# A change to a kernel

A Trainium2 kernel in raw Bass. Each change is traced through the code before it is run; then its result is given, and at the end why.

## The inputs

From the reference program:

~~~python
D_MODEL = 1024
BATCH = 1
SEQ = 256
DEPTH = 2
ATTN_HEADS = 8
ATTN_HEAD_DIM = 64
ATTN_V_DIM = 2 * ATTN_HEAD_DIM
ATTN_WIDTH = ATTN_HEADS * ATTN_V_DIM
Q_BLOCK = 128
NUM_BUCKETS = 32
MAX_DISTANCE = 128
SSM_INNER = 2 * D_MODEL
SSM_HEAD_DIM = 64
SSM_HEADS = SSM_INNER // SSM_HEAD_DIM
SSM_GROUPS = 4
SSM_STATE = 128
SSM_CONV = 5
SSM_CHUNK = 128
SSM_CONV_CH = SSM_INNER + 2 * SSM_GROUPS * SSM_STATE
MOE_GROUPS = 4
MOE_EXPERTS_PER_GROUP = 8
MOE_EXPERTS = MOE_GROUPS * MOE_EXPERTS_PER_GROUP
MOE_TOPK = 2
MOE_FF = 512
MOE_BLOCK = 128
Q_COLS = ATTN_HEADS * 2 * ATTN_HEAD_DIM
K_COLS = ATTN_HEADS * 2 * ATTN_HEAD_DIM
V_COLS = ATTN_WIDTH
Z_COLS = SSM_INNER
XBC_COLS = SSM_CONV_CH
DT_COLS = 2 * SSM_HEADS
GATE_COLS = D_MODEL
SPLITS = list(np.cumsum([Q_COLS, K_COLS, V_COLS, Z_COLS, XBC_COLS, DT_COLS, GATE_COLS]))
IN_COLS = Q_COLS + K_COLS + V_COLS + Z_COLS + XBC_COLS + DT_COLS + 2 * GATE_COLS
RMS_EPS = 1e-6
_drawn_inputs = setup_inputs
def setup_inputs(seed: int = 0) -> dict:
    key = jax.random.key(seed)
    ks = jax.random.split(key, 26)
    f32 = jnp.float32
    L = DEPTH
    def nrm(k, shape, scale):
        return jax.random.normal(k, shape, f32) * scale
    dt0 = jnp.exp(jax.random.uniform(ks[9], (L, 2, SSM_HEADS), f32, math.log(1e-3), math.log(1e-1)))
    return {
        "x": nrm(ks[0], (BATCH, SEQ, D_MODEL), 1.0),
        "norm1_g": 1.0 + nrm(ks[1], (L, D_MODEL), 0.02),
        "w_in": nrm(ks[2], (L, D_MODEL, IN_COLS), D_MODEL ** -0.5),
        "qk_norm_g": 1.0 + nrm(ks[3], (L, 2, ATTN_HEAD_DIM), 0.02),
        "lambda_qk": nrm(ks[4], (L, 4, ATTN_HEAD_DIM), 0.1),
        "attn_head_norm_g": 1.0 + nrm(ks[5], (L, ATTN_V_DIM), 0.02),
        "rel_bias": nrm(ks[6], (NUM_BUCKETS, ATTN_HEADS), 0.5),
        "conv_w": nrm(ks[7], (L, SSM_CONV, SSM_CONV_CH), SSM_CONV ** -0.5),
        "conv_b": nrm(ks[8], (L, SSM_CONV_CH), 0.02),
        "dt_bias": dt0 + jnp.log(-jnp.expm1(-dt0)),
        "a_log": jnp.log(jax.random.uniform(ks[10], (L, 2, SSM_HEADS), f32, 1.0, 16.0)),
        "d_skip": 1.0 + nrm(ks[11], (L, SSM_HEADS), 0.1),
        "ssm_norm_g": 1.0 + nrm(ks[12], (L, SSM_INNER), 0.02),
        "w_attn_out": nrm(ks[13], (L, ATTN_WIDTH, D_MODEL), ATTN_WIDTH ** -0.5),
        "w_ssm_out": nrm(ks[14], (L, SSM_INNER, D_MODEL), SSM_INNER ** -0.5),
        "w_out": nrm(ks[15], (L, D_MODEL, D_MODEL), D_MODEL ** -0.5),
        "norm2_g": 1.0 + nrm(ks[16], (L, D_MODEL), 0.02),
        "w_router_group": nrm(ks[17], (L, D_MODEL, MOE_GROUPS), D_MODEL ** -0.5),
        "b_router_group": nrm(ks[18], (L, MOE_GROUPS), 0.01),
        "w_router_expert": nrm(ks[19], (L, D_MODEL, MOE_EXPERTS), D_MODEL ** -0.5),
        "b_router_expert": nrm(ks[20], (L, MOE_EXPERTS), 0.01),
        "w_exp_gate": nrm(ks[21], (L, MOE_EXPERTS, D_MODEL, MOE_FF), D_MODEL ** -0.5),
        "w_exp_up": nrm(ks[22], (L, MOE_EXPERTS, D_MODEL, MOE_FF), D_MODEL ** -0.5),
        "w_exp_down": nrm(ks[23], (L, MOE_EXPERTS, MOE_FF, D_MODEL), MOE_FF ** -0.5),
    }
def setup_inputs(seed=0):
    import zlib
    import numpy as np
    out = dict(_drawn_inputs(seed))
    spreads = {}
    factors = {'b_router_group': 3.927}
    for name, (base, spread) in spreads.items():
        noise = np.random.default_rng([zlib.crc32(name.encode()), seed]).standard_normal(out[name].shape)
        drawn = base * np.exp(spread * noise) if base else spread * noise
        out[name] = jnp.asarray(drawn.astype(out[name].dtype))
    for name, factor in factors.items():
        out[name] = (out[name] * factor).astype(out[name].dtype)
    return out
~~~

## The kernel

This version passes the check below. Parts that the changes do not touch are left out, as marked.

~~~python
from contextlib import ExitStack
import numpy as np
import concourse.bass as bass
from concourse import mybir
F32 = mybir.dt.float32
F32R = mybir.dt.float32r
BF16 = mybir.dt.bfloat16
I32 = mybir.dt.int32
ALU = mybir.AluOpType
ACT = mybir.ActivationFunctionType
AX = mybir.AxisListType.X
P = 128
D = 1024
DEPTH = 2
TT = 2
KD = D // P
COLS = 512
HEADS, HD = 8, 64
# ... lines 19 to 22 left out
EXPERTS, GROUPS, PER_GROUP, FF = 32, 4, 8, 512
CAP = 64
PAIRS = PER_GROUP // 2
ALL_PAIRS = EXPERTS // 2
# ... lines 27 to 37 left out
SHARED = 5 * SSM_HEADS + GROUPS + EXPERTS + 4 * HD
SLOTS = 10
RING = 3
ORDER = (7, 3, 6, 4, 5, 8, 1, 2, 0, 9)
BLOCKS = 28
# ... lines 43 to 46 left out
HIGHS = 4
SLOT = KD * COLS
XBC0 = 3 * D + INNER
DT0 = XBC0 + INNER + 2 * SSM_GROUPS * STATE
GA0 = DT0 + 2 * SSM_HEADS
GM0 = GA0 + D
XT = INNER // P
# ... lines 54 to 59 left out
def feed(i):
    return [(name, b, k) for name, b, lo, hi in FEED for k in range(CHUNKS) if lo + k * (hi - lo) // CHUNKS == i]
# ... lines 62 to 70 left out
def bucket_onehot():
    width = 2 * TT * P
    oh = np.zeros((BUCKETS, width), np.float32)
# ... lines 74 to 83 stand in the diff
    f = [(("hT", k), 4 + k % 4) for k in range(KD)]
    for b in range(PB):
        f += [(("p", b, t), (2 * b + t) % 4) for t in range(TT)]
# ... lines 87 to 101 left out
    for i in range(ATT + 2):
# ... lines 103 to 105 left out
        if i < ATT:
            f += [(("D", j, q), 4), (("sc", i), 6)]
# ... lines 108 to 115 left out
        for name, _, k in feed(i):
            if k == CHUNKS - 1:
                f += [((name, 0, t), 2 * t) for t in range(TT)]
        if q == 0 and i < ATT:
            f.append((("st", j), 3))
# ... lines 121 to 184 left out
    for key, bank in fills:
# ... lines 186 to 192 left out
CHUNK_USE, CHUNKS_COUNTED = chunk_use()
class Phase:
    def __init__(self, layer, unit=None, group=None):
        self.layer, self.unit, self.group = layer, unit, group
# ... lines 197 to 199 left out
class Signal:
    def __init__(self, sem, mixer, unit, step=1, credit=0):
        self.sem, self.mixer, self.unit, self.step, self.credit = sem, mixer, unit, step, credit
    def at(self, ph, k):
        v = k * self.step + self.credit
        if ph.unit is not None:
            return self.sem, v + ph.unit * (self.unit * self.step)
        return self.sem, v + ph.layer * (self.mixer * self.step)
    def up(self, ph):
        ph.made[self] = ph.made.get(self, 0) + 1
        return self.sem, self.step
    def made(self, ph):
        return self.at(ph, ph.made[self])
def encoder(nc, x, columns, shared, w_router, w_dt, w_mix, rel_bias, w_exp_gate, w_exp_up, w_exp_down, out):
# ... lines 214 to 217 left out
    with ExitStack() as ctx:
        def sb(name, shape, dt=F32):
            return ctx.enter_context(nc.sbuf_tensor(name, shape, dt))
        def sig(name, mixer, unit, step=1, credit=0):
            return Signal(ctx.enter_context(nc.semaphore(name)), mixer, unit, step, credit)
# ... lines 223 to 234 left out
        def view(at, *shape, dt=F32):
            n = int(np.prod(shape))
            views[0] += 1
            v = nc.alloc_sbuf_tensor_at(f"view{views[0]}", [P, n], dt, offset=at_bytes + 4 * at)[:, :]
            if len(shape) == 2:
                return v.rearrange("p (a b) -> p a b", b=shape[1])
            if len(shape) == 3:
                return v.rearrange("p (a b c) -> p a b c", b=shape[1], c=shape[2])
            if len(shape) == 4:
                return v.rearrange("p (a b c d) -> p a b c d", b=shape[1], c=shape[2], d=shape[3])
            return v
# ... lines 246 to 248 left out
        X = view(region(2 * D), TT, D)
        r_xn = region(2 * D)
        r_q, r_k, r_v, r_x = region(2 * D), region(2 * D), region(2 * D), region(4 * D)
        r_cbt, r_rt = region(UNITS_SCAN * P), region(8 * TT * EXPERTS)
        r_lm = [region(4 * P) for _ in range(2)]
        slot_at += [r_q, r_v + D]
        slot8 = [view(a, KD, COLS) for a in slot_at]
        slot4 = [view(a, FF // P, D) for a in slot_at]
# ... lines 257 to 260 left out
        BCT = view(slot_at[5], BC, TT * P)
# ... lines 262 to 271 left out
        S = view(r_q, TT, PER_GROUP * CAP, dt=F32R)
        XNl = view(r_xn, TT, D, dt=F32R)
        Sg = view(r_q + 1024, TT, PER_GROUP * CAP)
        yeh, yel = (view(r_v + i * 2 * COLS, 2, COLS, dt=F32R) for i in range(2))
        Xtok = view(r_x, TT, INNER)
        ymTh, ymTl = (view(r, XT, TT * P, dt=F32R) for r in (r_x, slot_at[5]))
        rowT = view(r_x + 3 * D, KD, TT * P)
        xgT = view(r_x, KD, PER_GROUP * CAP)
        xgT1 = view(r_x + 3 * D, KD, HALF)
        yh, yl = (view(r_v + i * COLS, COLS, dt=F32R) for i in range(2))
        yh_end, yl_end = (view(r_x + 3 * D + i * COLS, COLS, dt=F32R) for i in range(2))
        BT = view(r_bt, HEADS, 384)
        r_w = region(2 * D)
        XNh = view(r_w, TT, D, dt=F32R)
        mgTh, mgTl = (view(r, KD, TT * P, dt=F32R) for r in (r_xn, r_w))
        sq = view(r_w, 2 * D)
# ... lines 288 to 292 left out
        ga0, gm0 = (view(r_g + i * 1024, TT, COLS) for i in range(2))
        sga, sgm = ([view(r + n * 1024, TT, COLS) for n in range(2)] for r in (r_v, r_w))
        junk = view(r_q, 2 * D)
        cbt = view(r_cbt, UNITS_SCAN, P)
        high2 = view(r_cbt, HIGHS, COLS, dt=F32R)
        M = view(r_m, GH, P)
        Lms = [view(r, 4 * P) for r in r_lm]
        dtwh, dtwl = (view(r, KD, 2 * SSM_HEADS, dt=F32R) for r in r_lm)
# ... lines 301 to 304 left out
        S2 = [view(r, TT, HALF, dt=F32R) for r in (r_dtm, r_rt)]
        assert top[0] == WORDS
        stb = sb("stb", [P, COLS])
# ... lines 308 to 314 stand in the diff
        identb = sb("identb", [P, P], BF16)
        pick = sb("pick", [3 * SSM_HEADS, SSM_HEADS], BF16)
        tri = sb("tri", [P, 2, P])
# ... lines 318 to 321 left out
        dec = sb("dec", [P, EXPERTS])
        maskh = sb("maskh", [P, TT, EXPERTS], BF16)
# ... lines 324 to 334 left out
        o_lq = o_rb + GROUPS + EXPERTS
        bc_dt, bc_al, bc_d, bc_rb = (bc[:, a:b] for a, b in ((0, o_al), (o_al, o_d), (o_d, o_rb), (o_rb, o_lq)))
        bc_lq = bc[:, o_lq:].rearrange("p (a b) -> p a b", b=HD)
        st = sb("stat", [P, 96])
# ... lines 339 to 344 left out
        rt = view(r_rt, 8 * TT * EXPERTS).rearrange("p (a t e) -> p a t e", t=TT, e=EXPERTS)
        Xd = view(r_rt, COLS)
# ... lines 347 to 351 left out
        rk = sb("rk", [P, TT, EXPERTS])
        gw = sb("gw", [P, TT, EXPERTS])
        sb_logit = sb("logit", [P, TT, LOGITS + PADS])
        l40 = sb("in_group", [P, TT, EXPERTS + PADS])
# ... lines 356 to 358 left out
        found_e = view(r_rt + 64, TT, EXPERTS + PADS)
# ... lines 360 to 363 left out
        drained = [sig(f"drained{b}", MIX_FILLS[b], 0, credit=1) for b in range(8)]
        ring_loads = [len(range(s, BLOCKS, RING)) - (s == 0) if s < RING else 0 for s in range(SLOTS)]
        first_loaded = [sig(f"first_loaded{i}", 1, 0, step=16) for i in range(QUARTERS)]
# ... lines 367 to 375 stand in the diff
        over_drained = list(zip(*(in_layers(f"over_drained{b}", 0, UNIT_FILLS[b], credit=1) for b in range(8))))
        over_loaded = list(zip(*(in_layers(f"over_loaded{s}", 0, PAIRS, step=16) for s in range(6))))
# ... lines 378 to 381 left out
        high_ready = sig("high_ready", BLOCKS * CHUNKS, 0)
        low_ready = sig("low_ready", BLOCKS * CHUNKS, 0)
        chunk_used = sig("chunk_used", CHUNKS_COUNTED, 0)
        tile_high = sig("tile_high", 2 * KD + HEADS + XT, 0)
        xnh_ready = sig("xnh_ready", 1, 0)
        xnl_ready = sig("xnl_ready", TT, 0)
# ... lines 388 to 394 stand in the diff
        u_ready = sig("u_ready", CT, 0)
        soft = sig("soft", 5, 0)
# ... lines 397 to 400 left out
        dtw_in = sig("dtw_in", 1, 0, step=16)
# ... lines 402 to 424 left out
        yeh_ready = sig("yeh_ready", 2 * ALL_PAIRS, 0)
        bt_in = sig("bt_in", 1, 0, step=16)
# ... lines 427 to 439 left out
        def drains(ph):
            return drained if ph.unit is None else over_drained[ph.layer]
# ... lines 442 to 446 left out
        def full(ph, *key):
            bank, n = ph.plan(key)
            return fills(ph)[bank].at(ph, n)
# ... lines 450 to 455 left out
        def drain(ph, *key):
            bank, _ = ph.plan(key)
            return drains(ph)[bank].up(ph)
        def out_of(ph, *key):
            bank, n = ph.plan(key)
            return drains(ph)[bank].at(ph, n)
        def expert_block(j, kind, e):
            n = 6 * j + 2 * kind + e
            return n, ORDER[n % SLOTS]
        def here(ph, j, kind, e):
            n, slot = expert_block(j, kind, e)
            return loaded[slot].at(ph, ring_loads[slot] + sum(parts_of(m) for m in range(n % SLOTS, n + 1, SLOTS)))
        def all_passed(eng, of, ph):
            for b in range(8):
                eng.wait_ge(*of[b].at(ph, of[b].mixer if ph.unit is None else of[b].unit))
            eng.sem_inc(s_anchor, 1)
        def bank(ph, *key):
            return PS[:, ph.plan(key)[0], :]
# ... lines 474 to 481 left out
        def chunk_free(ph, chunk):
            use = CHUNK_USE[chunk - HIGHS]
            return chunk_used.at(ph, use) if isinstance(use, int) else full(ph, *use)
        def ds(i, n):
            return bass.ds(i, n) if not isinstance(i, int) else slice(i, i + n)
        def check_made(ph, signals):
            for name, s in signals.items():
                want = s.mixer if ph.unit is None else s.unit
                assert ph.made.get(s, 0) == want, (name, ph.made.get(s, 0), want)
        block = ctx.enter_context(nc.Block())
        @block.sync
        def _(sp):
            for t in range(TT):
                sp.dma_start(X[:, t, :], x.rearrange("b (t p) d -> p (b t) d", p=P)[:, t, :]).then_inc(s_x[t], 16)
            sp.dma_start(rel[:, :], rel_bias).then_inc(s_rel, 16)
            sp.dma_start(oh.rearrange("p a b -> p (a b)"), onehot_dram).then_inc(s_rel, 16)
            def channel_vectors(l, ph):
                sp.dma_start(vcols[l][:, :], columns[ds(l, 1)].rearrange("a p c -> p (a c)")
                             ).then_inc(*columns_in.up(ph))
            def vectors(l, ph):
                def lr(a):
                    return a[ds(l, 1)]
                for dst, src in (
                    (bc[:, :], lr(shared).to_broadcast([P, SHARED])),
                    (wr[:, :, :].rearrange("p k c -> p (k c)"), lr(w_router).rearrange("a p c -> p (a c)")),
                ):
                    sp.dma_start(dst, src).then_inc(*small_in.up(ph))
            def step_weights(l, ph):
                def lr(a):
                    return a[ds(l, 1)]
                sp.dma_start(dtw[:, :, :].rearrange("p k c -> p (k c)"), lr(w_dt).rearrange("a p c -> p (a c)")
                             ).then_inc(*dtw_in.up(ph))
            def layer(l, last):
                ph = Phase(l)
                def lr(a):
                    return a[ds(l, 1)]
                blocks = [w_mix[ds(l * BLOCKS + b, 1)].rearrange("a p f -> p (a f)") for b in range(BLOCKS)]
                def load(j, kind, e):
# ... lines 520 to 534 stand in the diff
                    slot, cols = ORDER[n % SLOTS], slice(lo * COLS, hi * COLS)
                    src = (w_exp_gate, w_exp_up, w_exp_down)[n % 6 // 2][ds(l * EXPERTS + 2 * (n // 6) + n % 2, 1)]
                    to = (slot4 if n % 6 // 2 == 2 else slot8)[slot]
                    sp.dma_start(to.rearrange("p k f -> p (k f)")[:, cols], src.rearrange("a p f -> p (a f)")[:, cols]
                                 ).then_inc(*(signal or loaded[slot]).up(ph))
                def used(n):
                    j, kind = n // 6, n % 6 // 2
                    return full(ph, *(("g", j), ("u", j), ("y2", j, 1))[kind])
                if l:
                    sp.wait_ge(*filled[4].at(ph, -1))
                for part in range(QUARTERS):
                    cols = slice(part * SLOT // QUARTERS, (part + 1) * SLOT // QUARTERS)
                    sp.dma_start(slot8[0].rearrange("p k c -> p (k c)")[:, cols], blocks[0][:, cols]
                                 ).then_inc(*first_loaded[part].up(ph))
                for i, src in enumerate(blocks):
# ... lines 550 to 558 left out
                    sp.dma_start(slot8[i % RING].rearrange("p k c -> p (k c)"), src).then_inc(*loaded[i % RING].up(ph))
# ... lines 560 to 562 left out
                    if l and i == RING - 1:
                        sp.wait_ge(*full(Phase(l - 1), "s", ALL_PAIRS - 1, 1, 1))
# ... lines 565 to 583 left out
                    if i == FB + 11:
                        sp.wait_ge(*full(ph, "ws", 1, 1))
# ... lines 586 to 619 stand in the diff
                        sp.wait_ge(*flag_ready.at(ph, 1))
                        sp.sem_inc(s_anchor, 1)
                        over = sp.value_load(flag[0:1, 0:1], min_val=0, max_val=1)
# ... lines 623 to 625 left out
                for kind in (0, 1, 2):
                    first = 6 * (ALL_PAIRS - 1) + 2 * kind
                    for n in (first, first + 1):
                        sp.wait_ge(*used(n - SLOTS))
                    for part in range(QUARTERS):
                        for n in (first, first + 1):
                            load_part(n, part, QUARTERS, tail_loaded[kind][part])
                check_made(ph, {f"loaded{s}": loaded[s] for s in range(SLOTS)})
                with sp.If(over > 0):
                    all_passed(sp, filled, ph)
                    with sp.Fori(1, PASSES) as b:
                        with sp.Fori(0, GROUPS) as g:
                            unit(Phase(l, (b - 1) * GROUPS + g, g))
                    all_passed(sp, over_drained[l], Phase(l, UNITS - 1))
            def expert(ph, j, s):
                return ds(ph.layer * EXPERTS + ph.group * PER_GROUP + (2 * j + s), 1)
            def gate(ph, j, s):
                sp.dma_start(slot8[4 + s].rearrange("p k f -> p (k f)"), w_exp_gate[expert(ph, j, s)].rearrange("a p f -> p (a f)")
                             ).then_inc(*over_loaded[ph.layer][4 + s].up(ph))
            def up(ph, j, s):
                sp.dma_start(slot8[s].rearrange("p k f -> p (k f)"), w_exp_up[expert(ph, j, s)].rearrange("a p f -> p (a f)")
                             ).then_inc(*over_loaded[ph.layer][s].up(ph))
            def down(ph, j, s):
                sp.dma_start(slot4[2 + s].rearrange("p k f -> p (k f)"), w_exp_down[expert(ph, j, s)].rearrange("a p f -> p (a f)")
                             ).then_inc(*over_loaded[ph.layer][2 + s].up(ph))
            def pair(ph, j):
# ... lines 652 to 657 left out
                for s in range(2):
                    sp.wait_ge(*before(ph, "y2", j, 1))
                    down(ph, j, s)
            def unit(ph):
# ... lines 662 to 666 left out
            rows = out.rearrange("b (t p) d -> p (b t) d", p=P)
            for n in range(2):
                for t in range(TT):
                    cols = slice(n * COLS, (n + 1) * COLS)
                    sp.wait_ge(*out_of(Phase(DEPTH - 1), "s", ALL_PAIRS - 1, t, n))
                    sp.dma_start(rows[:, t, cols], X[:, t, cols]).then_inc(s_out, 16)
            sp.wait_ge(s_out, 16 * 2 * TT)
        @block.tensor
        def _(pe):
# ... lines 676 to 720 left out
            def layer(l):
# ... lines 722 to 784 left out
                for c in range(CT + 3):
# ... lines 786 to 799 left out
                    if 0 <= e < XT + SSM_GROUPS:
                        src = us[:, e % 3, :] if e < XT else BCT[:, e - XT, :]
# ... lines 802 to 811 left out
                def decay_sums(i):
                    j, q = i // 2, i % 2
                    c, g = j // SSM_GROUPS, j % SSM_GROUPS
                    pe.wait_ge(*free(ph, "D", j, q))
# ... lines 816 to 827 left out
                    ins.then_inc(*fill(ph, "D", j, q))
                def scores(i):
# ... lines 830 to 833 left out
                    for m in range(2):
                        rows = slice(m * HD, (m + 1) * HD)
# ... lines 836 to 849 left out
                for i in range(ATT + 2):
# ... lines 851 to 873 left out
                    if q and i < ATT:
                        pe.wait_ge(*out_of(ph, "st", j))
# ... lines 876 to 900 left out
                    if q == 0 and i < ATT:
                        pe.wait_ge(*xd_ready.at(ph, j + 1))
                        pe.wait_ge(*free(ph, "st", j))
                        pe.matmul(bank(ph, "st", j), Btok[:, 1 - c, g * P:(g + 1) * P], Xd[:, :],
                                  start=True, stop=True).then_inc(*fill(ph, "st", j))
# ... lines 906 to 982 left out
            def scatter(ph, j, t):
                for n in range(2):
                    pe.wait_ge(*out_of(ph, "y2", j, n))
# ... lines 986 to 991 left out
            def put_back(ph, j, n):
                pe.wait_ge(*out_of(ph, "y2", j, n))
# ... lines 994 to 1000 left out
            def first_pass(ph):
# ... lines 1002 to 1013 left out
                def first_gather(i, t, part):
                    for k in (2 * i, 2 * i + 1):
                        ins = pe.matmul(bank(ph, "xg", 0, i)[:, (k % 2) * HALF:(k % 2 + 1) * HALF],
                                        part[:, t, k * P:(k + 1) * P], S2[0][:, t, :],
                                        start=(part is XNh and t == 0 and k % 2 == 0),
                                        stop=(part is XNl and t == TT - 1), skip_group_check=True)
# ... lines 1020 to 1022 left out
                for i in range(4):
                    pe.wait_ge(*free(ph, "xg", 0, i))
                    for t in range(TT):
                        first_gather(i, t, XNh)
                pe.wait_ge(*xnl_ready.at(ph, 1))
                for i in range(4):
                    first_gather(i, 0, XNl)
                pe.wait_ge(*xnl_ready.at(ph, 2))
                for i in range(4):
                    first_gather(i, 1, XNl).then_inc(*fill(ph, "xg", 0, i))
# ... lines 1033 to 1044 left out
                for j in range(ALL_PAIRS):
                    h, at = j // 2, (j % 2) * 2 * CAP
                    for kind, name in enumerate(("g", "u")):
                        if j < ALL_PAIRS - 1:
                            pe.wait_ge(*here(ph, j, kind, 0))
                            pe.wait_ge(*here(ph, j, kind, 1))
                        pe.wait_ge(*free(ph, name, j))
                        for k in range(KD):
                            if kind == 0 and j % 2 == 0 and k % 2 == 0:
                                pe.wait_ge(*out_of(ph, "xg", h, k // 2))
# ... lines 1055 to 1071 stand in the diff
                            if j:
                                put_back(ph, j - 1, 0)
                    if j:
# ... lines 1075 to 1085 left out
                        turned_selection(j)
                    if gathered(j):
                        gather(h + 1, 1)
# ... lines 1089 to 1096 stand in the diff
                        return ins
                    if j < ALL_PAIRS - 1:
                        for e in range(2):
                            pe.wait_ge(*here(ph, j, 2, e))
                    if 0 < j < ALL_PAIRS - 1:
                        for n in range(2):
                            pe.wait_ge(*free(ph, "y2", j, n))
# ... lines 1104 to 1107 left out
                    else:
                        for n in range(2):
                            pe.wait_ge(*free(ph, "y2", j, n))
                        for k in range(FF // P):
                            if j:
# ... lines 1113 to 1119 stand in the diff
                        pe.sem_inc(s_anchor, 1)
                        over = pe.value_load(flag[0:1, 0:1], min_val=0, max_val=1)
                last = ALL_PAIRS - 1
                for lower in range(2):
                    for n in range(2):
                        if lower:
                            pe.wait_ge(*out_of(ph, "y2", last, n))
                        else:
                            pe.wait_ge(*yeh_ready.at(ph, 2 * last + n + 1))
                        rows = (yl_end if n else yl) if lower else (yh_end if n else yh)
                        for t in range(TT):
                            if not lower:
                                pe.wait_ge(*free(ph, "s", last, t, n))
                            ins = pe.matmul(bank(ph, "s", last, t, n), Gm[:, t * P:(t + 1) * P], rows,
# ... lines 1134 to 1137 left out
            def unit(ph):
                pe.wait_ge(*over_S[ph.layer].at(ph, 1))
                for k in range(KD):
                    pe.wait_ge(*free(ph, "xg", k))
                    for t in range(TT):
                        for part in (XNh, XNl):
                            ins = pe.matmul(bank(ph, "xg", k), part[:, t, k * P:(k + 1) * P], S[:, t, :],
                                            start=(t == 0 and part is XNh), stop=(t == TT - 1 and part is XNl))
# ... lines 1146 to 1149 left out
                for j in range(PAIRS):
# ... lines 1151 to 1179 left out
                    for n in range(2):
                        pe.wait_ge(*free(ph, "y2", j, n))
# ... lines 1182 to 1187 left out
                        ins.then_inc(*fill(ph, "y2", j, n))
# ... lines 1189 to 1194 left out
        def _(act):
# ... lines 1196 to 1199 left out
            def cast(ph, first, count):
                for chunk in range(first, first + count):
# ... lines 1202 to 1206 left out
                    if chunk == REST + HIGHS:
                        act.wait_ge(*M_ready.at(ph, 2 * UNITS_SCAN))
                        act.wait_ge(*full(ph, "st", UNITS_SCAN - 1))
                    if chunk >= HIGHS:
                        act.wait_ge(*chunk_free(ph, chunk))
                    nc.scalar.activation(highs(chunk), weights(slot8, chunk), ACT.Copy).then_inc(*high_ready.up(ph))
            def high_of(ph, dst, key, scale=None):
                act.wait_ge(*full(ph, *key))
                nc.scalar.activation(dst, bank(ph, *key)[:, 0:TT * P], ACT.Copy,
                                     **({} if scale is None else {"scale": scale})).then_inc(*tile_high.up(ph))
            def layer(l):
# ... lines 1218 to 1221 left out
                for i in range(2 * TT):
                    t, n = divmod(i, 2) if l == 0 else (i % 2, i // 2)
                    if l:
                        act.wait_ge(*out_of(Phase(l - 1), "s", ALL_PAIRS - 1, t, n))
# ... lines 1226 to 1321 left out
                for i in range(ATT + 2):
# ... lines 1323 to 1330 left out
                    if i < ATT:
                        if i >= 2:
                            act.wait_ge(*M_ready.at(ph, i - 1))
                        act.wait_ge(*full(ph, "D", j, q))
# ... lines 1335 to 1369 left out
                    if i < ATT and q == 0:
                        act.wait_ge(*full(ph, "st", j))
                        if j:
                            act.wait_ge(*full(ph, "off", j - 1))
                        nc.scalar.activation(stb[:, :], bank(ph, "st", j), ACT.Copy).then_inc(*drain(ph, "st", j))
# ... lines 1375 to 1442 left out
                check_made(ph, {"high_ready": high_ready, "tile_high": tile_high, "sumsq": sumsq, "u_ready": u_ready,
                                "softa": softa, "p_ready": p_ready, "rexp": rexp, "L_ready": L_ready})
# ... lines 1445 to 1474 left out
            def hidden_out(ph, j):
                act.wait_ge(*full(ph, "hh", j))
                act.wait_ge(*before(ph, "y2", j, 1))
                nc.scalar.activation(hhT.rearrange("p k t -> p (k t)"), PS[:, 2, :], ACT.Copy
                                     ).then_inc(*drain(ph, "hh", j))
            def selection_out(ph, j):
# ... lines 1481 to 1483 left out
                act.wait_ge(*free(ph, "y2", j, 1))
                nc.scalar.activation(Gm, PS[:, 7, 0:TT * P], ACT.Copy)
                for e in range(2):
                    rows = slice(e * CAP, (e + 1) * CAP)
# ... lines 1488 to 1490 left out
            def high_rows(ph, j, n):
                act.wait_ge(*full(ph, "y2", j, n))
# ... lines 1493 to 1499 left out
            def rest(ph, j):
                act.wait_ge(*full(ph, "hh", j))
                act.wait_ge(*before(ph, "y2", j, 1))
# ... lines 1503 to 1505 left out
                act.wait_ge(*free(ph, "y2", j, 1))
# ... lines 1507 to 1509 left out
                for n in range(2):
                    act.wait_ge(*full(ph, "y2", j, n))
                    nc.scalar.activation(yeh[:, n, :], PS[:, 3 + n, :], ACT.Copy, scale=gcol[:, 0:1]
                                         ).then_inc(*over_yeh[ph.layer].up(ph))
            def unit(ph):
# ... lines 1515 to 1523 left out
        def _(dve):
# ... lines 1525 to 1539 left out
                def link(ins):
                    ins.then_inc(*lam_step.up(ph))
                    dve.wait_ge(*lam_step.made(ph))
# ... lines 1543 to 1549 left out
            def layer(l):
                ph = Phase(l)
                def link(ins):
                    ins.then_inc(*dve_step.up(ph))
                    dve.wait_ge(*dve_step.made(ph))
# ... lines 1555 to 1571 left out
                def each(of):
                    for t in range(TT):
                        ins = of(t)
                        if t < TT - 1:
                            ins.then_inc(*dve_step.up(ph))
                    link(ins)
                def rsqrt_by_column(count, width):
# ... lines 1579 to 1586 left out
                    for step in range(3):
                        to = r if step == 2 else y
# ... lines 1589 to 1679 left out
                for c in range(CT):
                    x_ = bank(ph, "x", c)[:, 0:TT * P]
# ... lines 1682 to 1688 left out
                    for j in (0, 1, 3, 4):
                        o = j - 2
                        lo, hi = max(0, -o), TT * P - max(0, o)
# ... lines 1692 to 1696 left out
                for i in range(ATT + 2):
# ... lines 1698 to 1733 left out
                    if i < ATT:
                        Lm = Lms[i % 2]
                        dve.wait_ge(*L_ready.at(ph, i + 1))
                        v.tensor_tensor(Lm, PS[:, 5, :], Lm, ALU.add).then_inc(*drain(ph, "D", j, q))
# ... lines 1738 to 1751 left out
                        dve.wait_ge(*out_of(ph, "D", j, q))
# ... lines 1753 to 1796 left out
                for n in range(2):
                    for t in range(TT):
                        x_ = X[:, t, n * COLS:(n + 1) * COLS]
                        dve.wait_ge(*full(ph, "wo", n, t))
                        v.tensor_tensor(x_, bank(ph, "wo", n, t), x_, ALU.add).then_inc(*drain(ph, "wo", n, t))
# ... lines 1802 to 1805 left out
                r_row = rsqrt(TT, 8, D, r_ready)
# ... lines 1807 to 1836 left out
                def gates():
# ... lines 1838 to 1844 left out
                    each(lambda t: v.scalar_tensor_tensor(out=pick1[:, t, :], in0=l32[:, t, :], scalar=v1[:, t:t + 1],
                                                          in1=maskh[:, t, :], op0=ALU.is_equal, op1=ALU.mult))
                    link(v.tensor_tensor(pick2, maskh[:, :, :], pick1, ALU.subtract))
                    link(v.tensor_tensor(gw[:, :, :], pick1, wide(w1, EXPERTS), ALU.mult))
                    link(v.tensor_tensor(pick2, pick2, wide(w2, EXPERTS), ALU.mult))
# ... lines 1850 to 1869 left out
                for t in range(TT):
                    v.scalar_tensor_tensor(out=XNl[:, t, :], in0=X[:, t, :], scalar=r_row[:, t:t + 1],
                                           in1=XNh[:, t, :], op0=ALU.mult, op1=ALU.subtract
                                           ).then_inc(*xnl_ready.up(ph))
                v.tensor_tensor(rs4[:, 0], gl, wide(gmax, GROUPS), ALU.subtract).then_inc(*soft.up(ph))
                v.tensor_tensor(dd, v2, v1, ALU.subtract).then_inc(*soft.up(ph))
                v.tensor_reduce(cmax[:, :], PS[:, 1, 64:96], AX, ALU.max).then_inc(*drain(ph, "rank"))
                dve.wait_ge(*out_of(ph, "rank"))
# ... lines 1878 to 1883 stand in the diff
                    if j:
                        low_rows(ph, j - 1, 1)
                        add(ph, j - 1, 0)
                    if j % 2 == 0 and j // 2 + 1 < HALVES:
                        select(j // 2 + 1)
# ... lines 1889 to 1894 stand in the diff
                    if gathered(j):
                        gathered_out(j // 2 + 1, 3)
                    if j == 2:
# ... lines 1898 to 1900 left out
                    if j == ALL_PAIRS // 2 and l + 1 < DEPTH:
                        head_scales(Phase(l + 1))
                low_rows(ph, ALL_PAIRS - 1, 1)
                for n in range(2):
                    add(ph, ALL_PAIRS - 1, n)
                check_made(ph, {"dve_step": dve_step, "rs_in": rs_in, "xn_ready": xn_ready, "soft": soft,
# ... lines 1907 to 1909 left out
                with dve.If(over > 0):
                    all_passed(dve, drained, ph)
                    with dve.Fori(1, PASSES) as b:
# ... lines 1913 to 1916 left out
                        with dve.Fori(0, GROUPS) as g:
                            unit(Phase(l, (b - 1) * GROUPS + g, g))
# ... lines 1919 to 1923 left out
                v.tensor_tensor(hh, PS[:, 1, :], silug, ALU.mult).then_inc(*drain(ph, "u", j))
            def add(ph, j, n):
# ... lines 1926 to 1935 stand in the diff
                                       in1=yh_end if end else yh, op0=ALU.mult, op1=ALU.subtract
                                       ).then_inc(*drain(ph, "y2", j, n))
            def scaled_low(ph, j):
                dve.wait_ge(*out_of(ph, "G", j))
                for n in range(2):
                    dve.wait_ge(*full(ph, "y2", j, n))
                    dve.wait_ge(*over_yeh[ph.layer].at(ph, 2 * j + n + 1))
                    v.scalar_tensor_tensor(out=yel[:, n, :], in0=PS[:, 3 + n, :], scalar=gcol[:, 0:1],
                                           in1=yeh[:, n, :], op0=ALU.mult, op1=ALU.subtract
                                           ).then_inc(*drain(ph, "y2", j, n))
            def unit(ph):
                dve.wait_ge(*before(ph, "xg", 0))
                rkg, gwg = (a[:, :, ds(ph.group * PER_GROUP, PER_GROUP)] for a in (rk, gw))
# ... lines 1949 to 1979 left out
        def _(pool):
# ... lines 1981 to 2015 left out
            def layer(l):
# ... lines 2017 to 2035 left out
                def to_end(j):
                    c, g = j // SSM_GROUPS, j % SSM_GROUPS
                    d, o = 1 - c, 1 - c
                    if j:
                        pool.wait_ge(*full(ph, "st", j - 1))
# ... lines 2041 to 2081 left out
def blocked(w):
    n, rows, cols = w.shape
# ... lines 2084 to 2122 left out
    for i, (shape, dtype) in enumerate(_OUTS):
# ... lines 2124 to 2128 left out
~~~

## The check

Each version is built for the chip and then run in the instruction-level simulator with its race detector on. The run must end, and the outputs must be finite and agree with the reference within bounds. A version can fail by a data race, a semaphore race, a deadlock, NaN or inf, wrong values, a read of memory that it has not written, or a refusal by the build. The simulator fills memory that was never written with NaN and refuses most reads of bytes that still belong to an earlier tile.

## Change 1, to the kernel above

~~~diff
--- before.py
+++ after.py
@@ -74,10 +74,22 @@
     for j in range(width - 1):
         oh[int(bucket(np.array(TT * P - 1 - j))), j] = 1.0
     return oh
+HELD = {0: 7, 2: 6, 3: 7, 4: 4, 5: 6}
+SPARE = [(SLOTS + n, rows, KD) for n, rows in HELD.items()]
+REFILLS = (
+    ((SLOTS, SLOTS + 1), 0, 2, 1), ((SLOTS, SLOTS + 1), 2, 4, 2), ((SLOTS, SLOTS + 1), 4, 6, 3),
+    ((SLOTS, SLOTS + 1), 6, 8, ("g", 0)),
+    ((SLOTS + 2, SLOTS + 3), 0, 4, 4), ((SLOTS + 2, SLOTS + 3), 4, 8, ("u", 0)),
+    ((SLOTS + 4, SLOTS + 5), 0, 4, 5), ((SLOTS + 5,), 4, 8, ("y2", 0, 1)),
+    ((SLOTS + 6, SLOTS + 7), 0, 4, 6), ((SLOTS + 6, SLOTS + 7), 4, 8, ("g", 1)),
+    ((SLOTS + 8, SLOTS + 9), 0, 4, 7), ((SLOTS + 8, SLOTS + 9), 4, 8, ("u", 1)),
+)
+MARKS = ((0, 0, 1), (0, 0, 3), (0, 0, 5), (0, 1, 3), (0, 2, 1), (1, 0, 3), (1, 1, 3))
 def parts_of(n):
     if n >= 6 * ALL_PAIRS - 6:
         return 0
-    return {SLOTS: 5, SLOTS + 1: 5, SLOTS + 2: 2, SLOTS + 3: 2, SLOTS + 4: 2, SLOTS + 5: 2}.get(n, 1)
+    refills = sum(n in blocks for blocks, _, _, _ in REFILLS)
+    return refills + sum(n == m for m, _, _ in SPARE) if refills else 1
 def gathered(j):
     return j % 2 == 1 and j // 2 + 1 < HALVES
 def mixer_fills():
@@ -308,7 +320,8 @@
         dts = stb[0:2 * SSM_HEADS, 0:TT * P]
         silug, hh = Lms
         unused = (stb[:, :], view(r_dtw, COLS))
-        guests = [view(r, 2, COLS) for r in (r_v, r_lm[0])]
+        guests = {(0, 7): Lms[0], (2, 6): stb[:, :], (2, 7): Lms[1], (3, 7): unused[1],
+                  (4, 6): view(r_v, D), (4, 4): X[:, 0, :], (5, 6): X[:, 1, :]}
         hhT = stb.rearrange("p (k t) -> p k t", t=P)
         wr = sb("wr", [P, KD, GROUPS + EXPERTS])
         ident = sb("ident", [P, P])
@@ -367,9 +380,12 @@
         loaded = [sig(f"loaded{s}", ring_loads[s] + sum(parts_of(n) for n in range(ORDER.index(s), 6 * ALL_PAIRS, SLOTS)), 0,
                       step=16) for s in range(SLOTS)]
         tail_loaded = [[sig(f"tail_loaded{kind}_{i}", 2, 0, step=16) for i in range(QUARTERS)] for kind in (0, 1, 2)]
-        quarter_used = sig("quarter_used", 6, 0)
-        guest_loaded = [sig(f"guest_loaded{e}", 1, 0, step=16) for e in range(2)]
-        sixth_loaded = [sig(f"sixth_loaded{e}", 1, 0, step=16) for e in range(2)]
+        quarter_used = sig("quarter_used", len(MARKS), 0)
+        guest_groups = (((4, 6), (0, 7), (2, 7)), ((2, 6), (3, 7)), ((4, 4), (5, 6)))
+        guest_loaded = [sig(f"guest_loaded{i}", len(group), 0, step=16) for i, group in enumerate(guest_groups)]
+        def guest_here(ph, at):
+            i = next(i for i, group in enumerate(guest_groups) if at in group)
+            return guest_loaded[i].at(ph, len(guest_groups[i]))
         def in_layers(name, *how, **more):
             return [sig(f"{name}_{i}", *how, **more) for i in range(DEPTH)]
         over_filled = list(zip(*(in_layers(f"over_filled{b}", 0, UNIT_FILLS[b], credit=1) for b in range(8))))
@@ -388,7 +404,7 @@
         r_ready = sig("r_ready", 1, 0)
         small_in = sig("small_in", 2, 0, step=16)
         columns_in = sig("columns_in", 1, 0, step=16)
-        dve_step = sig("dve_step", 279, 0)
+        dve_step = sig("dve_step", 282, 0)
         sumsq = sig("sumsq", 2 * 4 + 8 + 1 + 2, 0)
         rs_in = sig("rs_in", 8, 0)
         xn_ready = sig("xn_ready", 4, 0)
@@ -520,15 +536,15 @@
                     n, slot = expert_block(j, kind, e)
                     src = (w_exp_gate, w_exp_up, w_exp_down)[kind][ds(l * EXPERTS + 2 * j + e, 1)]
                     to = (slot4 if kind == 2 else slot8)[slot]
-                    whole = SLOT - 3 * COLS if n < 2 else SLOT
+                    whole = HELD.get(n, KD) * COLS
                     sp.dma_start(to.rearrange("p k f -> p (k f)")[:, 0:whole], src.rearrange("a p f -> p (a f)")[:, 0:whole]
                                  ).then_inc(*loaded[slot].up(ph))
-                def load_guest(e):
-                    src = w_exp_gate[ds(l * EXPERTS + e, 1)].rearrange("a p f -> p (a f)")[:, SLOT - 2 * COLS:]
-                    sp.dma_start(guests[e].rearrange("p k f -> p (k f)"), src).then_inc(*guest_loaded[e].up(ph))
-                def load_sixth(e):
-                    src = w_exp_gate[ds(l * EXPERTS + e, 1)].rearrange("a p f -> p (a f)")[:, 5 * COLS:6 * COLS]
-                    sp.dma_start(unused[e], src).then_inc(*sixth_loaded[e].up(ph))
+                def load_guest(at):
+                    n, row = at
+                    to = guests[at]
+                    src = (w_exp_gate, w_exp_up, w_exp_down)[n // 2][ds(l * EXPERTS + n % 2, 1)].rearrange("a p f -> p (a f)")
+                    group = next(i for i, group in enumerate(guest_groups) if at in group)
+                    sp.dma_start(to, src[:, row * COLS:row * COLS + to.shape[-1]]).then_inc(*guest_loaded[group].up(ph))
                 def load_part(n, part, parts, signal=None):
                     load_rows(n, part * KD // parts, (part + 1) * KD // parts, signal)
                 def load_rows(n, lo, hi, signal=None):
@@ -586,34 +602,31 @@
                         load(0, 2, 0)
                 sp.wait_ge(*full(ph, "wa", 1, 1))
                 load(0, 2, 1)
-                load_guest(0)
+                for at in guest_groups[0]:
+                    load_guest(at)
                 load(1, 0, 0)
                 sp.wait_ge(*full(ph, "gT", KD - 1))
                 load(1, 1, 1)
                 sp.wait_ge(*full(ph, "wo", 0, 1))
                 load(1, 0, 1)
                 sp.wait_ge(*full(ph, "wo", 1, 1))
-                load_guest(1)
                 load(1, 1, 0)
                 sp.wait_ge(*sumsq.at(ph, 19))
-                for e in range(2):
-                    load_sixth(e)
-                for i, (lo, hi) in enumerate(((5, 8), (0, 1), (1, 2), (2, 4), (4, 5))):
-                    if i:
-                        sp.wait_ge(*quarter_used.at(ph, i))
-                    for n in (SLOTS, SLOTS + 1):
-                        if i == 0:
-                            sp.wait_ge(*here(ph, 0, 0, n - SLOTS))
-                        load_rows(n, lo, hi)
-                for part in range(2):
-                    sp.wait_ge(*(full(ph, "u", 0) if part else quarter_used.at(ph, 5)))
-                    for n in (SLOTS + 2, SLOTS + 3):
-                        load_part(n, part, 2)
-                for part in range(2):
-                    sp.wait_ge(*(full(ph, "y2", 0, 1) if part else quarter_used.at(ph, 6)))
-                    for n in (SLOTS + 4, SLOTS + 5):
-                        load_part(n, part, 2)
-                for n in range(SLOTS + 6, 6 * ALL_PAIRS - 6):
+                for at in guest_groups[1]:
+                    load_guest(at)
+                for n, lo, hi in SPARE:
+                    sp.wait_ge(*here(ph, 0, (n - SLOTS) // 2, n % 2))
+                    load_rows(n, lo, hi)
+                for t, at in enumerate(guest_groups[2]):
+                    sp.wait_ge(*xnl_ready.at(ph, t + 1))
+                    load_guest(at)
+                for blocks_, lo, hi, use in REFILLS:
+                    sp.wait_ge(*(quarter_used.at(ph, use) if isinstance(use, int) else full(ph, *use)))
+                    for n in blocks_:
+                        if n == SLOTS + 1 and lo == 0:
+                            sp.wait_ge(*here(ph, 0, 0, 1))
+                        load_rows(n, lo, min(hi, HELD.get(n - SLOTS, KD)))
+                for n in range(SLOTS + 10, 6 * ALL_PAIRS - 6):
                     sp.wait_ge(*used(n - SLOTS))
                     load(n // 6, n % 6 // 2, n % 2)
                     if n == 2 * SLOTS:
@@ -1055,17 +1068,16 @@
                             if j == ALL_PAIRS - 1 and k % 2 == 0:
                                 pe.wait_ge(*tail_loaded[kind][k // 2].at(ph, 2))
                             for e in range(2):
-                                if j == 0 and kind == 0 and k == KD - 2:
-                                    pe.wait_ge(*guest_loaded[e].at(ph, 1))
-                                if j == 0 and kind == 0 and k == 5:
-                                    pe.wait_ge(*sixth_loaded[e].at(ph, 1))
-                                rows = (unused[e] if j == 0 and kind == 0 and k == 5
-                                        else guests[e][:, k - KD + 2, :] if j == 0 and kind == 0 and k >= KD - 2
-                                        else slot8[expert_block(j, kind, e)[1]][:, k, :])
+                                at_row = (2 * kind + e, k)
+                                if j == 0 and at_row in guests:
+                                    pe.wait_ge(*guest_here(ph, at_row))
+                                    rows = guests[at_row]
+                                else:
+                                    rows = slot8[expert_block(j, kind, e)[1]][:, k, :]
                                 ins = pe.matmul(bank(ph, name, j)[e * CAP:(e + 1) * CAP, :],
                                                 xgT1[:, k, at + e * CAP:at + (e + 1) * CAP],
                                                 rows, start=(k == 0), stop=(k == KD - 1))
-                            if (j, kind, k) in ((0, 0, 0), (0, 0, 1), (0, 0, 3), (0, 0, 4), (0, 1, 3)):
+                            if (j, kind, k) in MARKS:
                                 ins.then_inc(*quarter_used.up(ph))
                         ins.then_inc(*fill(ph, name, j))
                         if kind == 0:
@@ -1089,8 +1101,14 @@
                     pe.wait_ge(*out_of(ph, "hh", j))
                     def down(n, k):
                         for e in range(2):
+                            rows = slot4[expert_block(j, 2, e)[1]][:, k, :]
+                            for at_row in guests:
+                                if j == 0 and at_row == (4 + e, 2 * k):
+                                    if n == 0:
+                                        pe.wait_ge(*guest_here(ph, at_row))
+                                    rows = guests[at_row]
                             ins = pe.matmul(PS[e * CAP:(e + 1) * CAP, 3 + n, :], hhT[:, k, e * CAP:(e + 1) * CAP],
-                                            slot4[expert_block(j, 2, e)[1]][:, k, n * COLS:(n + 1) * COLS],
+                                            rows[:, n * COLS:(n + 1) * COLS],
                                             start=(k == 0), stop=(k == FF // P - 1))
                         if k == FF // P - 1:
                             ins.then_inc(*fill(ph, "y2", j, n))
@@ -1113,7 +1131,7 @@
                                 pe.wait_ge(*tail_loaded[2][k].at(ph, 2))
                             for n in range(2):
                                 ins = down(n, k)
-                            if j == 0 and k == 1:
+                            if (j, 2, k) in MARKS:
                                 ins.then_inc(*quarter_used.up(ph))
                     if j == ALL_PAIRS // 2:
                         pe.wait_ge(*flag_ready.at(ph, 1))
@@ -1878,6 +1896,7 @@
                 v.tensor_scalar(flag[:, :], cmax[:, :], float(CAP), None, ALU.is_gt).then_inc(*flag_ready.up(ph))
                 gathered_out(0, 1)
                 gathered_out(0, 3)
+                link(v.tensor_tensor(st[:, 80:80 + TT], st[:, 0:TT], r_row, ALU.mult))
                 dve.wait_ge(*rexp.at(ph, 1))
                 gates()
                 for j in range(ALL_PAIRS):
@@ -1889,6 +1908,12 @@
                     gated(ph, j)
                     if j:
                         add(ph, j - 1, 1)
+                    if j == 1:
+                        for t in range(TT):
+                            for n in range(2):
+                                dve.wait_ge(*out_of(ph, "s", 0, t, n))
+                        each(lambda t: v.scalar_tensor_tensor(out=X[:, t, :], in0=XNl[:, t, :], scalar=st[:, 80 + t:81 + t],
+                                                              in1=X[:, t, :], op0=ALU.mult, op1=ALU.add))
                     if gathered(j):
                         gathered_out(j // 2 + 1, 1)
                     low_rows(ph, j, 0)
@@ -1926,10 +1951,17 @@
                 for t in range(TT):
                     x_ = X[:, t, n * COLS:(n + 1) * COLS]
                     dve.wait_ge(*full(ph, "s", j, t, n))
-                    v.tensor_tensor(x_, bank(ph, "s", j, t, n), x_, ALU.add
-                                    ).then_inc(*drain(ph, "s", j, t, n))
+                    if j == 0 and ph.unit is None:
+                        v.scalar_tensor_tensor(out=x_, in0=XNh[:, t, n * COLS:(n + 1) * COLS], scalar=st[:, 80 + t:81 + t],
+                                               in1=bank(ph, "s", j, t, n), op0=ALU.mult, op1=ALU.add
+                                               ).then_inc(*drain(ph, "s", j, t, n))
+                    else:
+                        v.tensor_tensor(x_, bank(ph, "s", j, t, n), x_, ALU.add
+                                        ).then_inc(*drain(ph, "s", j, t, n))
             def low_rows(ph, j, n):
                 end = j == ALL_PAIRS - 1 and n
+                if j == 0 and n == 0:
+                    dve.wait_ge(*full(ph, "y2", 0, 1))
                 dve.wait_ge(*out_of(ph, "G", j))
                 dve.wait_ge(*yeh_ready.at(ph, 2 * j + n + 1))
                 v.scalar_tensor_tensor(out=yl_end if end else yl, in0=PS[:, 3 + n, :], scalar=gcol[:, 0:1],
~~~

### Trace

1. Hunks in order.
 - Tables: `HELD`, `SPARE`, `REFILLS` and `MARKS` are new, and `parts_of` counts from them.
 - `guests` becomes a dict of seven row buffers: `Lms[0]`, `stb`, `Lms[1]`, `unused[1]`, a view of `r_v`, `X[:,0,:]`, `X[:,1,:]`.
 - `quarter_used` gets 7 marks; three `guest_loaded` groups replace the old guest and sixth semaphores. `dve_step` goes from 279 to 282.
 - sp: `load` holds back rows, guest loads move, and a refill table replaces the loops.
 - pe: gate, up and down rows may come from guests; marks come from `MARKS`.
 - dve: a scale is written to `st[:, 80:82]`, `X` is rebuilt from `XNh` and `XNl`, and `low_rows(0,0)` gets a wait.

2. Row units. `REFILLS` and `SPARE` count in KD = 8 rows of COLS = 512. For n = 4, 5 the slot is `slot4` with 4 rows of 1024, so row 6 of 8 is k = 3 and row 4 is k = 2. In `down`, `at_row == (4 + e, 2 * k)` gives (4, 6) for e = 0, k = 3; (4, 4) for e = 0, k = 2; (5, 6) for e = 1, k = 3. These are the three dict keys. `load_guest` copies `to.shape[-1]` = 1024 elements from 4·512 or 6·512, so whole rows. Shapes `[128, 512]` for the other four match `Lms` (4·P), `stb` and `unused[1]`. HELD agrees: block 0 lacks row 7, block 2 rows 6 and 7, block 3 row 7, block 4 rows 4 to 7, block 5 rows 6 and 7. All have guests.

3. Load counts. Refill n = 10: four entries + one spare = 5. n = 11: four, no spare = 4. n = 12: two + spare = 3; n = 13: 3. n = 14: (0,4) + spare (4,8) = 2. n = 15: (0,4), (4,8) + spare (6,8) = 3. n = 16 to 19: 2 each.
 sp issues n = 10: SPARE (7,8), then 0–2, 2–4, 4–6, and 6 to min(8, 7) = 7: five. n = 11: `HELD.get(1, 8)` = 8, four. n = 12: spare (6,8), 0–4, 4–6: three. n = 13: spare (7,8), 0–4, 4–7. n = 14: spare (4,8), 0–4. n = 15: spare (6,8), 0–4, 4–6. Blocks 16 to 19: HELD defaults to 8, two each. The loop then resumes at `SLOTS + 10` = 20. Every row is loaded once, and `loaded` totals agree.

4. Does a shared semaphore race? `here` for block n waits for the total through that block. Spare rows of n = 10 are issued after `here(ph, 0, 0, 0)` on sp, so block 0's count is complete first. n = 12 to 15 likewise wait for `here(0, 1..2, e)`. n = 11 waits at lo = 0 for `here(0,0,1)`. pe's waits for block 0 then see a value that only block 0's load can give. Blocks 16 to 19 are refilled after marks 6 and 7, made by pe after its `here` for blocks 6 to 9. That closes it.

5. Marks against rows. pe's order: (0,0,1) is 1, freeing gate rows 0–1; (0,0,3) is 2, rows 2–3; (0,0,5) is 3, rows 4–5. `("g", 0)` frees the rest. (0,1,3) is 4, up rows 0–3 for n = 12, 13; (0,2,1) is 5, down rows k = 0, 1, that is 0–3; (1,0,3) is 6; (1,1,3) is 7. Block 4's rows 4–7 went to guests, and n = 15's refill of rows 4–5 waits for `("y2", 0, 1)`. Is the mark at (0,2,1) after both n? `ins = down(n, k)` over n = 0, 1 and then the increment: yes, and matmuls complete in order. Is `down` the k-outer path for j = 0? `if 0 < j < ALL_PAIRS - 1` excludes j = 0, so j = 0 takes the `else`. The guest wait with `n == 0` therefore comes before n = 1.
 Does sp deadlock? The refills follow pe's program order: 1, 2, 3, g0, 4, u0, 5, y2, 6, g1, 7, u1. Pair 1's `here` for n = 6 to 9 concerns loads issued earlier; pair 2 needs 12 to 17, of which 16, 17 need marks 6 and `("g", 1)`. Those need only pair 1. No cycle.

6. Guest buffers and their earlier users. Group 0, loaded after `full(wa,1,1)`: `r_v` first 1024 words, `Lms[0]`, `Lms[1]`. The former code loaded `guests` `r_v` (2·COLS) at this point and `r_lm[0]` only after `full(wo,1,1)`. Now both `Lms` are loaded after `wa`. `Lms` are last used in the scan: act's exp writes them, dve's ADD goes into `Lm`, and M is made from them. `dtwh, dtwl` alias them too, earlier. `wa` is the attention projection, and whether it follows the last unit's scan depends on lines left out; sp has already waited `full(ph, "ws", 1, 1)` at `FB + 11`, and `ws` consumes the normed scan output, hence all M and thus all `Lm` reads. That orders them.
 Later users: `silug, hh = Lms`. silug = `Lms[0]` is written by act for pair 0 after `full("g", 0)` presumably; the guest (0,7) is read by gate 0's last matmul, so the fill covers it. hh = `Lms[1]` is written by `v.tensor_tensor(hh, PS[:, 1, :], silug, ...)` after the up fill; guest (2,7) is the last up row. Closed by those fills, since hh reads the up bank.

7. `r_v` first 1024 words. `yh, yl = (view(r_v + i * COLS, COLS...)`: yh is words 0–511, yl 512–1023. The guest (4,6) is read at k = 3 for both n. yh (act `high_rows`, n = 0) could start at `full("y2", 0, 0)`, when pe's n = 1, k = 3 matmul has yet to read `rows[:, 512:1024]`, which is yl's half. yh overlaps columns 0–511, read by n = 0's matmul only, done at that fill. yl by `low_rows(0,0)` covers 512–1023 and now waits for `full(ph, "y2", 0, 1)`. That added wait is exactly for this. Also `sga` sits on `r_v` at 0 and 1024: sga[0] is `TT·COLS` = 1024 words from `r_v`, used by the gates of the mix. The passing code loaded the same 1024 words of `r_v` at the same place, so the use of these words is unchanged: the same bytes at the same point in sp's stream.

8. `stb` and `unused[1]`, group 1, loaded after `sumsq` 19. The old `load_sixth` wrote `unused[0]` = `stb` and `unused[1]` there. `stb` is next written as `hhT` by act `hidden_out` after `full("hh", 0)`: `hh` transposes follow the up product, whose k = 6 row is the guest. Closed: pe program order. `unused[1]`, at `r_dtw`, is now read until up k = 7 rather than gate k = 5. Is anything written there later? Other views on `r_dtw` are not printed; `dtw` itself is reloaded by `step_weights` for layer 1. Where sp issues that is left out, near or after `n == 2 * SLOTS` (n = 20), after mark 7 and u1 waits. The line after it is cut, but n = 20 already waits past pair 0.

9. `X` as guest, group 2. `X[:,t,:]` gets the weights after `xnl_ready` t + 1. `XNl[:, t]` is the last printed read of `X[:, t]`, on dve. Other readers of X, on act: `XNh` and sumsq, both before XNl by `in1=XNh`. Are there X reads between there and pair 0's add? The router reads X through `rowT`, made from pe transposes before XNl, per lines left out. Does `xnl_ready` complete per t? It fires on completion, so the DMA is ordered.
 The X content is destroyed: rebuilt as X = (XNh + XNl)·scale. XNh + XNl = X·r_row, so scale must be 1/r_row. The code writes `st[:, 80:82] = st[:, 0:2] * r_row`. If `st[:, 0:TT]` holds the mean square (plus eps), ms·r = sqrt(ms) = 1/r. `rsqrt(TT, 8, D, r_ready)` computes from `st`; whether columns 0–1 hold mean + eps or the raw sum is in lines left out. `r` may lie elsewhere in st: the second argument 8 may be the column. Precision: XNh is an F32R high part, XNl the remainder rounded to F32R, so the loss is tiny.

10. Pair 0's add with the new formula: `x_ = XNh * scale + bank("s",0,t,n)`, written over the guest in X. Is the guest read finished? `full("s", 0, t, n)` comes from `scatter`/`put_back`, later on pe than all down matmuls. Yes. Operands: in0 SBUF, in1 PSUM, scalar `[P,1]` SBUF; one PSUM tensor input. All start in partition 0. Legal.
 Are XNh and XNl intact? XNh is `view(r_w, TT, D)`, XNl is `r_xn`; they feed gathers of all halves, up to late pairs, and the overflow unit, so they must live on.

11. The j = 1 rebuild `X = XNl * scale + X`. In iteration j = 1, `add(ph, 0, 0)` comes in the first part and `add(ph, 0, 1)` after `gated`. Then the waits `out_of("s", 0, t, n)` cover the four adds, and `each` does t = 0, 1. `each` issues one `dve_step` for t = 0 and links the last: 2 increments. The scale link adds 1: 279 + 3 = 282. It agrees. Is `add(1, n)` after it ordered? `link` waits only for the `made` count, which totals both. X reads by others: none until layer end. So ordered.
 `st[:, 80:82]`, written and linked before the j loop: the add's scalar is safe. Does another use of `st` columns 80, 81 fall between? `st` has 96 columns; what the names `w1`, `w2`, `v1`, `gmax` stand for and the body of `head_scales`, called at j = 8, lie in left-out lines; the last use of 80 is j = 1, before head_scales. `gates()` runs after the write and could overwrite it only in left-out lines.

12. The `low_rows(0,0)` wait: does `full("y2", 0, 1)` depend on dve's `low_rows(0,0)`? For j = 0 both y2 banks fill in the k loop after `free("y2",0,n)` for both n. Those frees for j = 0 refer to earlier fills. The fill depends on guests (5,6) in `X`, loaded after `xnl_ready`, and not on dve's `low_rows(0,0)` or anything later on dve. No cycle. In `unit`, `low_rows` is not called; `scaled_low` is.
 sp: group 2 loads come after the SPARE waits `here(0, 2, 1)`, all issued. No cycle with pe.

13. Does SPARE's destination race? n = 10's row 7 goes into the slot of block 0, row 7 of which was never loaded for block 0. n = 14's rows 4–7 go to slot `ORDER[4]` = 5, n = 12's 6–7 to slot 6, n = 13's row 7 to slot 4, n = 15's 6–7 to slot 8. `yeh`, `ymTh` and `BCT` views sit on `slot_at[5]`: ymTl covers XT·256 = 4096 words, the whole slot, read by `ws`; block 4 (`load(0, 2, 0)`) sits there too, after a printed neighbour of `full(ws,1,1)`. The spare follows later. Slots 6, 4 and 8 may carry other views in the tails; the former whole loads of blocks 2, 3 and 5 wrote those tails even earlier, so later writes are no less ordered unless something still uses them.

14. Weighing. The waits, counts and buffer lifetimes close on printed lines. The riskiest access is the `X` guest with its rebuild; it is closed by `full("s", 0, t, n)`, the `out_of("s", 0, t, n)` waits and the 282 count. The remaining doubt is what `st[:, 0:TT]` holds, which is not printed. The forecast is a pass, with wrong values as the alternative.

Verdict before the run: it passes the check (chance of passing: 77 in 100).

### Result

The version failed with a data race.

~~~text
RaceCondition: Single-core race (core 0)
WRITE(view75_123) without proper synchronization with prior op READ(view73_121) which is Pool instruction #268, but this WRITE is only synchronized with Pool instructions through #264. The current op is SDMA packets on HWDGE queue of SP (qSPDynamicHW) engines 0,1,2,3,4,5,6,7,8,9,10,11,12,13,14,15 (#47 on engine 0).
Prior Instruction I-23184 :  PL TensorTensor wait:S[high_ready]>=212 out=[dt.float32r@view24_72_set+1536:[[4096, 128], [1, 512]]] in=[dt.float32@view4_52_set+1536:[[4096, 128], [1, 512]], dt.float32r@view73_121_set+1536:[[2048, 128], [1, 512]]] op=AluOpType.subtract  update:S[low_ready]++1
Current Instruction I-223 :  SP DMACopy out=[dt.float32@view75_123_set:[[512, 128], [1, 512]]] in=[dt.float32@in_w_exp_gate_dram_set+3584:[[4096, 128], [1, 512]]] queue=qSPDynamicHW mode=Copy oob_is_err=True cce_op=AluOpType.bypass single_packet=False ant_dge_precooked=True  update:S[guest_loaded0]+=16
~~~

## Trying a fix

The current instruction, an SP DMA, writes `view75_123` from `in_w_exp_gate` offset 3584 = 7·512: guest (0, 7), into `Lms[0]`. Pool's prior subtract reads `view73_121` at 1536, row 3 of a 4 by 512 float32r view: `high2`, whose 2048 words start at `r_cbt`. With `r_rt` = 512 words and, likely, 1024 in `r_cbt`, row 3 is `r_lm[0]`. Its wait `high_ready` >= 212 belongs to a late mixer chunk. Only Pool instructions through #264 are synchronized, not #268. Step 6 considered only the scan's users. Change 1 moved this guest from after `full(ph, "wo", 1, 1)` to after `wa`. A repair can load it after `wo`. Guest (2, 7) in `Lms[1]` was moved the same way and goes back too; (4, 6) in `r_v` keeps its old wait.

~~~diff
--- before.py
+++ after.py
@@ -603,6 +603,5 @@
                 sp.wait_ge(*full(ph, "wa", 1, 1))
                 load(0, 2, 1)
-                for at in guest_groups[0]:
-                    load_guest(at)
+                load_guest(guest_groups[0][0])
                 load(1, 0, 0)
                 sp.wait_ge(*full(ph, "gT", KD - 1))
@@ -611,4 +610,6 @@
                 load(1, 0, 1)
                 sp.wait_ge(*full(ph, "wo", 1, 1))
+                for at in guest_groups[0][1:]:
+                    load_guest(at)
                 load(1, 1, 0)
                 sp.wait_ge(*sumsq.at(ph, 19))
~~~

Both `Lms` rows are written where the passing kernel wrote `r_lm[0]` and its successor, after the last `wo` product that consumes the mixer's chunks. `guest_loaded0` still gets three increments, and pe waits for all 48, so no partial count matters. No new wait enters sp. What remains is a fault hidden behind this one: the contents of `st[:, 0:TT]`, unprinted readers of `X`, or tails of slots filled by `SPARE`. A pass is more likely than not. Chance of passing: 77 in 100.

The patched version passed the check.

The run confirms that loading after `full(ph, "wo", 1, 1)` removes the race and shows no second fault; it was not run on a chip. If `r_cbt` holds the likely 1024 words, the order for (2, 7) is more than `high2` needs, giving up that early load. "moved this guest" is false: earlier row 7 of block 0 went to `r_v`; `r_lm` held rows 6 and 7 of block 1, and (2, 7) was no guest. Step 6 also considered `dtwh, dtwl`.

## Why change 1 failed

A DMA must be ordered after the compute instructions that read its bytes, and those that read through a view that overruns its region count among them. The rule comes from the code and the message. Before the change, the wait on `full(ph, "wo", 1, 1)` in front of the load into `r_lm` supplied that order. With the likely 1024 words in `r_cbt`, whose size `UNITS_SCAN` is not printed, `r_lm[1]` begins at word 2048 from `r_cbt`, past the end of `high2`. A chip is exposed too: the Trainium skill's architecture page has engines synchronise only through semaphores, so the DMA can replace weights being read.

The trace in hindsight. Step 6 went wrong. It recorded that the earlier code loaded "`r_lm[0]` only after `full(wo,1,1)`", then accepted the earlier point because `ws` "consumes the normed scan output, hence all M and thus all `Lm` reads". It assumed that the scan and `dtwh, dtwl` were the only earlier users of those bytes, and never set the size of `high2` against its regions. The printed act wait at `chunk == REST + HIGHS` on `M_ready` and `"st"` also points to `high2` being filled over scan buffers after the scan, though `highs` is not printed.

Step 13 puts `yeh` and `ymTh` on `slot_at[5]`: `yeh, yel` are views at `r_v`, and `ymTh` is at `r_x`, with only `ymTl` on `slot_at[5]`. Its close for slots 6, 4 and 8 leaned on the former loads. Step 14's claim that buffer lifetimes "close on printed lines" falls with step 6. Step 10's "must live on" is no proof. The doubt of step 9 about `st[:, 0:TT]` is settled for the simulator: the patched version keeps those lines and passes.

To carry over. When a load into a reused region is moved earlier, or a new load is put into it at an earlier point, list every view whose start plus size reaches those bytes, including views that overrun their own region, and find what the old, later wait was guarding.
